# A change to a kernel

A Trainium2 kernel in raw Bass. Each change is traced through the code before it is run; then its result is given, and at the end why.

## The inputs

From the reference program:

~~~python
D_MODEL = 1024
BATCH = 1
SEQ = 512
DEPTH = 1
N_META = 16
BLOCK = 128
PAD = BLOCK - N_META
CHUNK = 64
HG_HEADS = D_MODEL // 128
HG_DK = 128
HG_DV = 128
HG_KDIM = HG_HEADS * HG_DK
HG_WIDTH = HG_HEADS * HG_DV
DA_HEADS = D_MODEL // 128
DA_D = 64
DA_WIDTH = DA_HEADS * 2 * DA_D
ROPE_DIM = DA_D // 4
ROPE_THETA = 500000.0
EPS = 1e-6
PROJ_SIZES = (HG_KDIM, HG_KDIM, HG_WIDTH, HG_WIDTH,
              DA_WIDTH, DA_WIDTH, DA_WIDTH, DA_WIDTH, D_MODEL, D_MODEL)
PROJ_WIDTH = sum(PROJ_SIZES)
kernel_name = "hgrn2_diffattn_gated_hybrid"
_drawn_inputs = setup_inputs
def setup_inputs(seed: int = 0) -> dict:
    key = jax.random.key(seed)
    ks = jax.random.split(key, 14)
    f32 = jnp.float32
    nrm = lambda k, shape, s: jax.random.normal(k, shape, f32) * s
    return {
        "x": nrm(ks[0], (BATCH, SEQ, D_MODEL), 1.0),
        "meta_tokens": nrm(ks[1], (N_META, D_MODEL), 1.0),
        "norm_g": 1.0 + nrm(ks[2], (DEPTH, D_MODEL), 0.02),
        "w_in": nrm(ks[3], (DEPTH, D_MODEL, PROJ_WIDTH), D_MODEL ** -0.5),
        "hg_lb_logits": nrm(ks[4], (DEPTH + 1, HG_KDIM), 0.5),
        "hg_norm_g": 1.0 + nrm(ks[5], (DEPTH, HG_DV), 0.02),
        "da_lambda": nrm(ks[6], (DEPTH, 4, DA_D), 0.1),
        "da_norm_g": 1.0 + nrm(ks[7], (DEPTH, 2 * DA_D), 0.02),
        "w_branch_a": nrm(ks[8], (DEPTH, HG_WIDTH, D_MODEL), HG_WIDTH ** -0.5),
        "w_branch_b": nrm(ks[9], (DEPTH, DA_WIDTH, D_MODEL), DA_WIDTH ** -0.5),
        "w_out": nrm(ks[10], (DEPTH, D_MODEL, D_MODEL), D_MODEL ** -0.5),
        "final_g": 1.0 + nrm(ks[11], (D_MODEL,), 0.02),
    }
def setup_inputs(seed=0):
    import zlib
    import numpy as np
    out = dict(_drawn_inputs(seed))
    spreads = {}
    factors = {'norm_g': 3.44, 'hg_norm_g': 8.0, 'da_norm_g': 8.0, 'final_g': 2.827}
    for name, (base, spread) in spreads.items():
        noise = np.random.default_rng([zlib.crc32(name.encode()), seed]).standard_normal(out[name].shape)
        drawn = base * np.exp(spread * noise) if base else spread * noise
        out[name] = __import__('jax').numpy.asarray(drawn.astype(out[name].dtype))
    for name, factor in factors.items():
        out[name] = (out[name] * factor).astype(out[name].dtype)
    return out
~~~

## The kernel

This version passes the check below. Parts that the changes do not touch are left out, as marked.

~~~python
import numpy as np
import concourse.bass as bass
from concourse import mybir
F32 = mybir.dt.float32
F32R = mybir.dt.float32r
BF16 = mybir.dt.bfloat16
U32 = mybir.dt.uint32
ALU = mybir.AluOpType
ACT = mybir.ActivationFunctionType
AX = mybir.AxisListType
P = 128
D = 1024
SEQ = 512
META = 16
TOK = META + SEQ
KT = D // P
HEADS = D // P
CH = SEQ // P
NT = CH + 1
EPS = 1e-6
LAM_INIT = 0.2
DA_D = 64
SCALE = DA_D ** -0.5
ROPE_DIM = DA_D // 4
ROPE_THETA = 500000.0
NEG = -1e30
LEVELS = [1 << i for i in range(7)]
MASKED = 5
X_ORDER = (0, 1, CH, 2, 3)
HQ, HF, HI, HZ, AQ, AK, AV, AZ, GA, GB = (i * D for i in range(10))
UNIT = 1024
SLOTS = 4
RAW = 2
SECTIONS = 8
COLS = (HF, HQ, AK, AQ, HI, HZ, AV, AZ)
AHEAD = 4
T0 = SECTIONS * HEADS
T_UNITS = 4 * KT
O0 = T0 + T_UNITS
ALL_UNITS = O0 + 8
HG_STEPS = ["l1", "l2", "l4", "l8", "l16", "l32", "l64", "keys", "values", "sums", "out", "turn"]
AT_STEPS = ["s0", "s1", "values", "t0", "s2", "a0", "t1", "a1", "t2", "s3", "a2", "t3", "a3", "turn"]
HG, AT = len(HG_STEPS), len(AT_STEPS)
HG_AT = dict(zip(HG_STEPS, (3, 8, 11, 14, 17, 20, 23, 26, 29, 32, 35, 40)))
AT_AT = dict(zip(AT_STEPS, (22, 26, 29, 31, 32, 34, 37, 39, 42, 44, 46, 52, 54, 60)))
def constants():
    ident = np.eye(P, dtype=np.float32)
    q, k = np.arange(P)[:, None], np.arange(P)[None, :]
    bias = np.where(k <= q, np.float32(0), np.float32(NEG)).astype(np.float32)
    masks = np.zeros((P, MASKED, P // 2), np.uint32)
    s = np.arange(P)[:, None]
    j = np.arange(P // 2)[None, :]
    for i, m in enumerate(LEVELS[:MASKED]):
        t = (j // m) * 2 * m + m + j % m
        masks[:, i, :] = (s // (2 * m) == t // (2 * m)) & (s % (2 * m) < m)
    half = ROPE_DIM // 2
    inv = np.float32(ROPE_THETA) ** (-np.arange(half, dtype=np.float32) * np.float32(2.0) / np.float32(ROPE_DIM))
    ang = np.arange(TOK, dtype=np.float32)[None, :] * inv.astype(np.float32)[:, None]
    cos, sin = np.cos(ang), np.sin(ang)
    rope = np.zeros((P, 2, TOK), np.float32)
    rope[:, 0, :] = 1.0
    for c in (0, DA_D):
        rope[c:c + half, 0], rope[c + half:c + ROPE_DIM, 0] = cos, cos
        rope[c:c + half, 1], rope[c + half:c + ROPE_DIM, 1] = -sin, sin
    return {"c_ident": ident, "c_bias": bias, "c_masks": masks, "c_rope": rope}
def build(nc, x, meta_tokens, norm_g, w_in, lb_logits, hg_norm_g, da_lambda, da_norm_g,
          w_branch_a, w_branch_b, w_out, final_g, c_ident, c_bias, c_masks, c_rope, out):
# ... lines 68 to 73 left out
    def at(name, shape, dt, offset):
        size = int(np.prod(shape[1:])) * (2 if dt == BF16 else 4)
        return nc.alloc_sbuf_tensor_at(name, shape, dt, offset=offset), offset + (size + 31) // 32 * 32
    base = 16512
    uT_hi, o = at("uT_hi", [P, KT, TOK], F32R, base)
# ... lines 79 to 93 left out
    ident_bf, o = at("ident_bf", [P, P], BF16, o)
    bias_bf, o = at("bias_bf", [P, P], BF16, o)
# ... lines 96 to 103 left out
    tg, _ = at("tg", [P, 4, SEQ], F32, region_w)
# ... lines 105 to 124 left out
    qT_lo, o = at("qT_lo", [P, SEQ], F32R, o)
    e1, o = at("e1", [P, 2, TOK], F32, o)
    e2, o = at("e2", [P, 2, TOK], F32, o)
    shuf = e2[:, 1, :]
    vT_a, o = at("vT_a", [P, TOK], F32, o)
    vT_b, o = at("vT_b", [P, TOK], F32, o)
    v_a, o = at("v_a", [P, NT, P], F32, o)
    assert o <= 229344
    lam_in, _ = at("lam_in", [P, 4, DA_D], F32, region_w)
    rows_in, _ = at("rows_in", [2 * HEADS + 2, P], F32, region_w + 4096)
    bias_in, _ = at("bias_in", [P, P], F32, region_w + 8192)
    lam_pr, _ = at("lam_pr", [P, 2, DA_D], F32, region_w + 12288)
    m_hi, o2 = at("m_hi", [P, KT, SEQ], F32R, region_m)
    m_lo, o2 = at("m_lo", [P, KT, SEQ], F32R, o2)
    t_gate, o2 = at("t_gate", [P, 2, SEQ], F32, o2)
    t_m, o2 = at("t_m", [P, 2, SEQ], F32, o2)
    x_res, o3 = at("x_res", [P, CH, D], F32, base)
    g_fin, o3 = at("g_fin", [P, D], F32, o3)
    taken = [0]
    def cols(n):
        taken[0] += n
        return small[:, taken[0] - n:taken[0]]
    lbt = cols(2 * HEADS + 2)
    f_mul, f_neg, f_add, e_0, e_1, e_m = (cols(HEADS) for _ in range(6))
    gain_a, gain_b, neg_lam, lam2, warm = cols(1), cols(1), cols(1), cols(2), cols(NT)
    ss, ms, rstd, half_neg, ss2 = (cols(NT) for _ in range(5))
    mx, nb, lsum, rl, mx2, lsum2 = (cols(2) for _ in range(6))
    ps = nc.alloc_psum_tensor("ps", [P, 8, 512], F32)
    def bank(i):
        return ps[:, i, :]
    B_HG, B_S, B_T, B_A = 3, 4, 6, 7
    PAIR = ps[:, 0:2, 0:TOK // 2]
    def level_bank(e):
        return B_S + 1 if e in (2, 4) else B_HG
    sem = nc.alloc_semaphore
    ident_in, norm_in, meta_in, rows_ready, tables_in = (sem(n) for n in (
        "ident_in", "norm_in", "meta_in", "rows_ready", "tables_in"))
    x_loaded = [sem(f"x_loaded{i}") for i in range(CH)]
    xres_loaded, stored = sem("xres_loaded"), sem("stored")
    w_loaded = [sem(f"w_loaded{i}") for i in range(RAW)]
    slot_free = sem("slot_free")
    hi_ready, lo_ready, w_used = sem("hi_ready"), sem("lo_ready"), sem("w_used")
# ... lines 167 to 171 left out
    dve_own = sem("dve_own")
    k_ready, lvl_ready, lvl_taken = sem("k_ready"), sem("lvl_ready"), sem("lvl_taken")
    hg_done, at_done = sem("hg_done"), sem("at_done")
    ktok_ready, va_ready, st_ready = sem("ktok_ready"), sem("va_ready"), sem("st_ready")
    vb_ready = sem("vb_ready")
# ... lines 177 to 180 left out
    meta_scored = sem("meta_scored")
    nb_ready, exp_done, p_ready, pT_ready = sem("nb_ready"), sem("exp_done"), sem("p_ready"), sem("pT_ready")
    gate_taken, y_taken, m_sum, mhi_ready, mlo_ready = (sem(n) for n in (
        "gate_taken", "y_taken", "m_sum", "mhi_ready", "mlo_ready"))
    o_done, o_taken, o_sq, o_half, o_gained, o_ms, o_rstd, y_left, y_right = (sem(n) for n in (
        "o_done", "o_taken", "o_sq", "o_half", "o_gained", "o_ms", "o_rstd", "y_left", "y_right"))
    def convert_hi(act, u, slot, loads):
        act.wait_ge(w_loaded[slot % RAW], 16 * loads)
        if not isinstance(u, int) or u >= SLOTS:
            act.wait_ge(w_used, u - SLOTS + 1)
        act.activation(w_hi[:, slot, :], w_raw[:, slot % RAW, :], ACT.Copy).then_inc(hi_ready, 1)
    def convert_lo(eng, u, slot):
        eng.wait_ge(hi_ready, u + 1)
        eng.tensor_tensor(w_lo[:, slot, :], w_raw[:, slot % RAW, :], w_hi[:, slot, :].bitcast(F32),
                          ALU.subtract).then_inc(lo_ready, 1)
    def hg(h, step):
        return HG * (h + 1) + HG_STEPS.index(step) + 1
    def atn(h, step):
        return AT * (h + 1) + AT_STEPS.index(step) + 1
    def n_keys(b):
        return META + (b + 1) * P
    block = nc.Block()
    with block:
        @block.sync
        def _(sp):
            def load(u, slot, src):
                if not isinstance(u, int):
                    sp.wait_ge(lo_ready, u - RAW + 1)
                    sp.sem_inc(slot_free, 1)
                elif u >= RAW:
                    sp.wait_ge(lo_ready, u - RAW + 1)
                slot = slot % RAW
                sp.dma_start(w_raw[:, slot, :].rearrange("p (k n) -> p k n", k=src.shape[1]), src) \
                    .then_inc(w_loaded[slot], 16)
            def section(h, s, u, slot):
                load(u, slot, w_in[:, :, bass.ds(h * P + COLS[s], P)])
# ... lines 217 to 261 left out
            for i in range(CH):
                for half, ready in enumerate((y_left, y_right)):
                    sp.wait_ge(ready, i + 1)
                    sp.dma_start(out[i * P:(i + 1) * P, 512 * half:512 * (half + 1)],
                                 y_out[:, i, 512 * half:512 * (half + 1)]).then_inc(stored, 16)
            sp.wait_ge(stored, 16 * 2 * CH)
        @block.gpsimd
# ... lines 269 to 285 left out
        def _(pe):
            def three(dst, w, rhs, start, stop):
                pe.matmul(dst, w[0], rhs[0], start=start, stop=False, skip_group_check=True)
                pe.matmul(dst, w[0], rhs[1], start=False, stop=False, skip_group_check=True)
                return pe.matmul(dst, w[1], rhs[0], start=False, stop=stop, skip_group_check=True)
# ... lines 291 to 321 left out
            def merge_gate(i, ks):
                n = T0 + i
                if ks[0] == 0:
                    pe.wait_ge(lo_ready, n + 1)
                    pe.wait_ge(sec_taken, n - 1)
                for k in ks:
                    w = tuple(a[:, i, k * P:(k + 1) * P] for a in (w_hi, w_lo))
                    rhs = tuple(a[:, k, META:TOK] for a in (uT_hi, uT_lo))
                    last = three(bank(0 if i % 2 == 0 else 2), w, rhs, k == 0, k == KT - 1)
                if ks[-1] == KT - 1:
                    last.then_inc(w_used, 1)
            def half_section(s, half):
                n = (TOK if s == 0 else SEQ) // 2
                dst = PAIR[:, half, :] if s == 0 else bank(2)[:, half * n:(half + 1) * n]
                at_t = half * n + TOK - 2 * n
                pe.wait_ge(lo_ready, s + 1)
                pe.wait_ge(u_ready_lo, (3, NT)[half])
                for k in range(KT):
                    last = three(dst, tuple(a[:, s, k * P:(k + 1) * P] for a in (w_hi, w_lo)),
                                 tuple(a[:, k, at_t:at_t + n] for a in (uT_hi, uT_lo)), k == 0, k == KT - 1)
                if half == 1:
                    last.then_inc(w_used, 1)
# ... lines 344 to 358 left out
            def level(h, e):
                dst = bank(level_bank(e))
                if e == 1:
                    pe.wait_ge(k_ready, h + 1)
                    for c in range(CH):
                        mm = pe.matmul(ps[:, B_HG + c // 2, (c % 2) * 192:(c % 2 + 1) * 192],
                                       kk[:, META + c * P:META + (c + 1) * P], q_1[:, c, :], start=True, stop=True)
                    mm.then_inc(hg_done, 1)
                    return
                pe.wait_ge(lvl_ready, 7 * h + e - 1)
# ... lines 369 to 381 left out
                else:
                    for i in range(CH // 2):
                        second = qq[:, 2 * i * P:2 * (i + 1) * P]
                        mm = pe.matmul(dst[:, i * P:(i + 1) * P].rearrange("p (b m) -> p b m", m=m),
                                       k_first[:, i * P:(i + 1) * P],
                                       second.rearrange("p (b two m) -> p b two m", two=2, m=m)[:, :, 1, :],
                                       start=True, stop=True)
                mm.then_inc(hg_done, 1)
            def keys_token_major(h):
                pe.wait_ge(lvl_ready, 7 * h + 7)
                pe.wait_ge(lvl_taken, 7 * h + 7)
                for c in range(CH - 1):
                    pe.transpose(bank(B_HG)[:, c * P:(c + 1) * P],
                                 kk[:, META + c * P:META + (c + 1) * P], ident[:, :])
                pe.transpose(bank(B_HG)[0:META, (CH - 1) * P:], kk[:, 0:META], ident[:, :]).then_inc(hg_done, 1)
            def values_token_major(vT, b, done):
                for c in range(CH):
                    mm = pe.transpose(bank(b)[:, c * P:(c + 1) * P],
                                      vT[:, META + c * P:META + (c + 1) * P], ident[:, :])
                mm.then_inc(done, 1)
            def state_sums(h):
                pe.wait_ge(va_ready, h + 1)
                g = bank(B_HG)
                for c in range(CH - 1):
                    pe.matmul(g[:, (c + 1) * P:(c + 2) * P], k_tok[:, c, :], v_a[:, c, :], start=True, stop=True)
                pe.matmul(g[:, 0:P], k_tok[:, CH - 1, :], v_a[:, CH, :], start=True, stop=True) \
                    .then_inc(hg_done, 1)
            def outputs(h):
                pe.wait_ge(st_ready, h + 1)
                for c in range(CH):
                    dst = bank(B_HG)[:, c * P:(c + 1) * P]
                    pe.matmul(dst, aa[:, c, :], v_a[:, c, :], start=True, stop=False)
                    mm = pe.matmul(dst, qq[:, c * P:(c + 1) * P], st[:, c, :], start=False, stop=True)
                mm.then_inc(hg_done, 1)
            def turn(h, branch, b, done):
                pe.wait_ge(on_ready, 2 * h + 1 + branch)
                for c in range(CH):
                    mm = pe.transpose(bank(b)[:, c * P:(c + 1) * P], on[:, c, :], ident[:, :])
                mm.then_inc(done, 1)
            def scores(h, b):
                if b == 0:
                    pe.wait_ge(rope_ready, h + 1)
                else:
                    pe.wait_ge(exp_done, 8 * h + 2 * b)
                if b == CH - 1:
                    pe.wait_ge(pT_ready, 4 * h + b)
                n = n_keys(b)
                at_k = 0 if b < CH - 1 else META
                half = [slice(comp * DA_D, (comp + 1) * DA_D) for comp in range(2)]
                q_b = slice(b * P, (b + 1) * P)
                def meta(comp):
                    return pe.matmul(bank(B_T)[:, comp * META:(comp + 1) * META], qT[half[comp], q_b],
                                     kT[half[comp], 0:META], start=True, stop=True)
                passes = ((qT, kT),) if b == 0 else ((qT_hi, kT_hi), (qT_hi, kT_lo), (qT_lo, kT_hi))
                if b == CH - 1:
                    meta(0).then_inc(meta_scored, 1)
                for i, (q, k) in enumerate(passes):
                    for comp in range(2):
                        pe.matmul(bank(B_S + comp)[:, 0:n - at_k], q[half[comp], q_b], k[half[comp], at_k:n],
                                  start=i == 0, stop=False, skip_group_check=True)
                if b == CH - 1:
                    pe.wait_ge(meta_scored, h + 1)
                    meta(1)
                for comp in range(2):
                    mm = pe.matmul(bank(B_S + comp)[:, n - at_k - P:n - at_k], ident_bf[:, :], bias_bf[:, :],
                                   start=False, stop=True, skip_group_check=True)
                mm.then_inc(at_done, 1)
            def turn_probs(h, b):
                pe.wait_ge(p_ready, 4 * h + b + 1)
                p = e1[:, b % 2, :]
                if b == 0:
                    pe.wait_ge(vb_ready, h + 1)
                    pe.transpose(bank(B_T)[0:META, 256:256 + P], vT_b[:, 0:META], ident[:, :])
                else:
                    pe.wait_ge(pT_ready, 4 * h + b)
                for j in range(b + 1):
                    pe.transpose(bank(B_T)[:, j * P:(j + 1) * P], p[:, META + j * P:META + (j + 1) * P],
                                 ident[:, :])
                dst = bank(B_T if b < CH - 1 else B_A)[0:META, 3 * P:]
                pe.transpose(dst, p[:, 0:META], ident[:, :]).then_inc(at_done, 1)
            def attend(h, b):
                pe.wait_ge(pT_ready, 4 * h + b + 1)
                dst = bank(B_A)[:, b * P:(b + 1) * P]
                for j in range(b + 1):
                    pe.matmul(dst, pT[:, j, :], v_b[:, j, :], start=(j == 0), stop=False)
                pe.matmul(dst, pT[:, CH, :], v_b[:, CH, :], start=False, stop=True) \
                    .then_inc(at_done, 1)
            def head(h, last):
                for t in range(SECTIONS * KT):
# ... lines 471 to 508 left out
            def product(u, slot, rhs, dst):
                pe.wait_ge(lo_ready, u + 1)
                for k in range(KT):
                    w = tuple(a[:, slot, k * P:(k + 1) * P] for a in (w_hi, w_lo))
                    last = three(dst, w, tuple(a[:, k, :] for a in rhs), k == 0, k == KT - 1)
                last.then_inc(w_used, 1)
# ... lines 515 to 533 left out
            def project(j, c, t):
                for k in range(2):
                    mt = tuple(a[:, 2 * c + k, t * P:(t + 1) * P] for a in (m_hi, m_lo))
                    ws = tuple(a[:, c, 512 * k:512 * (k + 1)] for a in (w_hi, w_lo))
                    last = three(bank(4 * j + t), mt, ws, c == 0 and k == 0, c == 3 and k == 1)
                return last
# ... lines 540 to 555 left out
        def _(act):
# ... lines 557 to 567 left out
            def square_x(n):
                i = X_ORDER[n]
                m = P if i < CH else META
                act.wait_ge(*((x_loaded[i], 16) if i < CH else (meta_in, 16)))
                if n > 0:
                    act.wait_ge(x_squared, n)
                act.activation(x_sq[0:m, :], x_in[0:m, i, :], ACT.Square, accum_out=ss[0:m, i:i + 1]) \
                    .then_inc(x_squared, 1)
            def turned_x(n):
                i = X_ORDER[n]
                act.wait_ge(x_turned, n + 1)
                if i == CH:
                    act.activation(uT_hi[:, :, 0:META], bank(3)[:, 0:KT * META].rearrange("p (k t) -> p k t", k=KT),
                                   ACT.Copy).then_inc(u_ready_hi, 1)
                    return
                for g in range(2):
                    ins = act.activation(uT_hi[:, 4 * g:4 * g + 4, META + i * P:META + (i + 1) * P],
                                         bank(4 + 2 * (i % 2) + g).rearrange("p (k t) -> p k t", k=4), ACT.Copy)
                ins.then_inc(u_ready_hi, 1)
            square_x(0)
            square_x(1)
# ... lines 589 to 599 left out
            act.wait_ge(v_pre, 4)
            act.activation(lam2, lam2, ACT.Exp).then_inc(a_pre, 1)
            act.wait_ge(v_pre, 7)
            act.activation(e_0, e_0, ACT.Exp).then_inc(a_pre, 1)
            act.activation(e_1, e_1, ACT.Exp).then_inc(a_pre, 1)
            def take(h, s):
                act.wait_ge(w_used, SECTIONS * h + s + 1)
                pair = lambda t: t.rearrange("p (b t) -> p b t", b=2)
                if s == 0:
                    act.wait_ge(hg_done, hg(h - 1, "keys"))
                    act.activation(pair(kk[:, :]), PAIR, ACT.Tanh, scale=0.5).then_inc(sec_taken, 1)
                elif s == 1:
                    act.wait_ge(hg_done, hg(h - 1, "l2"))
                    act.activation(q_1[:, :, 0:P], bank(2).rearrange("p (c t) -> p c t", c=CH), ACT.Copy) \
                        .then_inc(sec_taken, 1)
                elif s == 2:
                    act.wait_ge(at_done, atn(h - 1, "s3"))
                    act.activation(pair(kT[:, :]), PAIR, ACT.Copy).then_inc(sec_taken, 1)
                elif s == 3:
                    act.wait_ge(at_done, atn(h - 1, "s3"))
                    act.activation(qT[:, :], bank(2), ACT.Copy).then_inc(sec_taken, 1)
                elif s == 4:
                    act.wait_ge(hg_done, hg(h - 1, "values"))
                    act.activation(pair(vT_a[:, :]), PAIR, ACT.Copy).then_inc(sec_taken, 1)
                elif s == 6:
                    act.wait_ge(at_done, atn(h - 1, "t0"))
                    act.activation(pair(vT_b[:, :]), PAIR, ACT.Copy).then_inc(sec_taken, 1)
                else:
                    act.wait_ge(gate_ready, 2 * h + (2 if s == 5 else 3))
                    act.activation(th_z[:, :], bank(2), ACT.Tanh, scale=0.5)
                    act.activation(z_g[:, :], bank(2), ACT.Copy, scale=(gain_a if s == 5 else gain_b)) \
                        .then_inc(sec_taken, 1)
            act.wait_ge(g_pre, 5)
            for n in range(AHEAD):
                if n > 0:
                    take(0, n - 1)
                convert_hi(act, n + 3, (n + 3) % SLOTS, (n + 3) // RAW + 1)
            def square(h, branch, b, done, step):
                act.wait_ge(done, step)
                act.activation(sq[:, :, :].rearrange("p c d -> p (c d)"), bank(b), ACT.Square) \
                    .then_inc(o_squared, 1)
            def exps(h, b):
                act.wait_ge(nb_ready, 4 * h + b + 1)
                act.wait_ge(at_done, atn(h - 1, f"t{b + 2}") if b < 2 else atn(h, f"t{b - 2}"))
                n = n_keys(b)
                for comp in range(2):
                    e = (e1, e2)[comp][:, b % 2, :]
                    if b < CH - 1:
                        ins = act.activation(e[:, 0:n], bank(B_S + comp)[:, 0:n], ACT.Exp, bias=nb[:, comp:comp + 1],
                                             scale=SCALE, accum_out=lsum[:, comp:comp + 1])
                    else:
                        act.activation(e[:, 0:META], bank(B_T)[:, comp * META:(comp + 1) * META], ACT.Exp,
                                       bias=nb[:, comp:comp + 1], scale=SCALE, accum_out=lsum2[:, comp:comp + 1])
                        ins = act.activation(e[:, META:n], bank(B_S + comp), ACT.Exp, bias=nb[:, comp:comp + 1],
                                             scale=SCALE, accum_out=lsum[:, comp:comp + 1])
                    ins.then_inc(exp_done, 1)
            def probs_out(h, b):
                act.wait_ge(at_done, atn(h, f"t{b}"))
                if b == 0:
                    act.activation(v_b[0:META, CH, :], bank(B_T)[0:META, 256:256 + P], ACT.Copy)
                act.activation(pT[:, 0:b + 1, :].rearrange("p j q -> p (j q)"), bank(B_T)[:, 0:(b + 1) * P], ACT.Copy)
                act.activation(pT[0:META, CH, :], bank(B_T if b < CH - 1 else B_A)[0:META, 3 * P:], ACT.Copy) \
                    .then_inc(pT_ready, 1)
            def values_out(h, b, v, done, step, ready):
                act.wait_ge(done, step)
                act.activation(v[:, 0:CH, :].rearrange("p c d -> p (c d)"), bank(b), ACT.Copy).then_inc(ready, 1)
            def rotated_hi(h, n):
                act.wait_ge(rotated, 2 * h + n + 1)
                act.activation((kT_hi, qT_hi)[n][:, :], (kT, qT)[n][:, :], ACT.Copy).then_inc(rothi_ready, 1)
            def split_hi(h, branch):
                act.wait_ge(og_ready, 2 * h + 3 + branch)
                act.activation((oa_hi, ob_hi)[branch][:, bass.ds(h, 1), :].rearrange("p a t -> p (a t)"),
                               og[:, :], ACT.Copy).then_inc(oghi_ready, 1)
            def head(h, last):
                def period(p):
                    if p == 0:
                        take(h, 3)
                    elif p <= SECTIONS - AHEAD:
                        take(h, p + 3)
                    elif not last:
                        take(h + 1, p - 5)
                    else:
                        gate_out(p - 5)
                def conv(p):
                    convert_hi(act, SECTIONS * h + 7 + p, (7 + p) % SLOTS, SECTIONS // RAW * h + (7 + p) // RAW + 1)
                period(0)
                rotated_hi(h, 0)
                period(1)
                period(2)
                rotated_hi(h, 1)
                conv(0)
                exps(h, 0)
                period(3)
                conv(1)
                act.wait_ge(hg_done, hg(h, "keys"))
                act.activation(k_tok[:, 0:CH - 1, :].rearrange("p c d -> p (c d)"), bank(B_HG)[:, 0:(CH - 1) * P],
                               ACT.Copy)
                act.activation(k_tok[0:META, CH - 1, :], bank(B_HG)[0:META, (CH - 1) * P:], ACT.Copy) \
                    .then_inc(ktok_ready, 1)
                exps(h, 1)
                values_out(h, B_T, v_b, at_done, atn(h, "values"), vb_ready)
                values_out(h, B_HG, v_a, hg_done, hg(h, "values"), va_ready)
                probs_out(h, 0)
                period(4)
                conv(2)
                exps(h, 2)
                square(h, 0, B_HG, hg_done, hg(h, "out"))
                conv(3)
                probs_out(h, 1)
                period(5)
                conv(4)
                probs_out(h, 2)
                split_hi(h, 0)
                exps(h, 3)
                conv(5)
                period(6)
                conv(6)
                probs_out(h, 3)
                square(h, 1, B_A, at_done, atn(h, "a3"))
                period(7)
                conv(7)
                split_hi(h, 1)
            def gate_out(i):
                act.wait_ge(w_used, T0 + i + 1)
                if i == 0:
                    act.wait_ge(on_ready, 2 * HEADS - 1)
                act.activation(tg[:, i, :], bank(0 if i % 2 == 0 else 2), ACT.Tanh, scale=0.5) \
                    .then_inc(sec_taken, 1)
            with act.Fori(0, HEADS - 1) as h:
                head(h, False)
            head(HEADS - 1, True)
            gate_out(3)
            def merge_hi(d):
                act.wait_ge(m_sum, d + 1)
                act.activation(m_hi[:, bass.ds(d, 1), :].rearrange("p a t -> p (a t)"), t_m[:, 0, :], ACT.Copy,
                               scale=0.5).then_inc(mhi_ready, 1)
            def ahead(u, at_u, loads):
                convert_hi(act, u, at_u % SLOTS, loads)
# ... lines 738 to 757 left out
            def square_out(j, t):
                act.wait_ge(o_taken, CH * j + t + 1)
                if j + t > 0:
                    act.wait_ge(o_sq, CH * j + t)
                act.activation(y_sq[:, :], y_out[:, t, 512 * j:512 * (j + 1)], ACT.Square,
                               accum_out=(ss, ss2)[j][:, t:t + 1]).then_inc(o_sq, 1)
            def finish_left(t):
                act.wait_ge(o_gained, t + 1)
                act.wait_ge(o_rstd, t + 1)
                act.activation(y_out[:, t, 0:512], y_out[:, t, 0:512], ACT.Copy, scale=rstd[:, t:t + 1]) \
                    .then_inc(y_left, 1)
# ... lines 769 to 774 left out
        def _(dve):
            own = [0]
            def pre(ins):
                own[0] += 1
                ins.then_inc(v_pre, 1)
                return own[0]
            def norm_x(n):
                i = X_ORDER[n]
                m = P if i < CH else META
                dve.wait_ge(x_rstd, n + 1)
                if n == 0:
                    dve.wait_ge(norm_in, 16)
                dve.scalar_tensor_tensor(x_in[0:m, i, :], x_in[0:m, i, :], rstd[0:m, i:i + 1], g_in[0:m, :],
                                         ALU.mult, ALU.mult).then_inc(x_normed, 1)
            def mean_x(n):
                i = X_ORDER[n]
                m = P if i < CH else META
                dve.wait_ge(x_squared, n + 1)
                dve.tensor_scalar(ms[0:m, i:i + 1], ss[0:m, i:i + 1], 1.0 / D, EPS, ALU.mult, ALU.add) \
                    .then_inc(x_ms, 1)
            def turned_x(n):
                i = X_ORDER[n]
                dve.wait_ge(u_ready_hi, n + 1)
                if i == CH:
                    dve.tensor_tensor(uT_lo[:, :, 0:META], bank(3)[:, 0:KT * META].rearrange("p (k t) -> p k t", k=KT),
                                      uT_hi[:, :, 0:META].bitcast(F32), ALU.subtract).then_inc(u_ready_lo, 1)
                    return
                for g in range(2):
                    lo, hi = (a[:, 4 * g:4 * g + 4, META + i * P:META + (i + 1) * P] for a in (uT_lo, uT_hi))
                    ins = dve.tensor_tensor(lo, bank(4 + 2 * (i % 2) + g).rearrange("p (k t) -> p k t", k=4),
                                            hi.bitcast(F32), ALU.subtract)
                ins.then_inc(u_ready_lo, 1)
            mean_x(0)
            mean_x(1)
# ... lines 809 to 862 left out
            OWN = 52
            def head(h):
                count = [0]
                def chained():
                    dve.wait_ge(dve_own, OWN * h + count[0])
                def mark(ins):
                    count[0] += 1
                    ins.then_inc(dve_own, 1)
                def chain(ins):
                    mark(ins)
                    chained()
                def conv(p):
                    convert_lo(dve, SECTIONS * h + 7 + p, (7 + p) % SLOTS)
                def gate(branch):
                    dve.wait_ge(sec_taken, SECTIONS * h + 6 + 2 * branch)
                    dve.scalar_tensor_tensor((gate_a, gate_b)[branch][:, :], th_z[:, :], 1.0, z_g[:, :], ALU.add,
                                             ALU.mult).then_inc(gate_ready, 1)
                first_products = ps[:, B_HG:B_HG + 2, 0:384].rearrange("p b (c t) -> p b c t", c=2)
                def next_level(m):
# ... lines 882 to 902 left out
                    if beside:
                        chained()
                        ins = dve.tensor_copy(
                            k_first.rearrange("p (b m) -> p b m", m=2 * m),
                            kk[:, META:].rearrange("p (b two m) -> p b two m", two=2, m=2 * m)[:, :, 0, :])
                    ins.then_inc(lvl_ready, 1)
                    if m == 1:
                        for b in range(2):
# ... lines 911 to 915 left out
                def take_level(e):
                    src = bank(level_bank(e))
                    m = LEVELS[e - 1]
                    if e <= MASKED:
                        for c in range(CH):
                            dst = aa[:, c, :].rearrange("p (b two m) -> p b two m", two=2, m=m)[:, :, 1, :]
                            got = src[:, c * 64:(c + 1) * 64] if e > 1 else first_products[:, c // 2, c % 2, P:]
                            ins = dve.copy_predicated(dst, masks[:, e - 1, :].rearrange("p (b m) -> p b m", m=m),
                                                      got.rearrange("p (b m) -> p b m", m=m))
                        ins.then_inc(lvl_taken, 1)
                        return
                    if m == 64:
                        dve.tensor_copy(v_a[0:META, CH, :], src[0:META, 256:256 + P])
                    for j in range(P // m):
                        c, s = divmod(2 * m * j, P)
                        ins = dve.tensor_copy(
                            aa[s:s + m, c:CH:2, s + m:s + 2 * m],
                            src[j * m:(j + 1) * m, 0:2 * P].rearrange("p (i t) -> p i t", i=2)[:, :, j * m:(j + 1) * m])
                    ins.then_inc(lvl_taken, 1)
                def step_level(e):
                    next_level(LEVELS[e - 1])
                    take_level(e)
                def norm(branch, b):
                    dve.wait_ge(o_squared, 2 * h + branch + 1)
                    chain(dve.tensor_reduce(ss[:, 0:CH], sq[:, :, :], AX.X, ALU.add))
                    dve.tensor_scalar(ms[:, 0:CH], ss[:, 0:CH], 1.0 / P, EPS, ALU.mult, ALU.add) \
                        .then_inc(ms_ready, 1)
                    dve.wait_ge(rstd_ready, 2 * h + branch + 1)
                    r = rstd[:, 0:CH].rearrange("p (c a) -> p c a", a=1).to_broadcast([P, CH, P])
                    dve.tensor_tensor(on[:, :, :], bank(b).rearrange("p (c d) -> p c d", c=CH), r,
                                      ALU.mult).then_inc(on_ready, 1)
                def gated(branch):
                    dve.wait_ge(*((hg_done, hg(h, "turn")) if branch == 0 else (at_done, atn(h, "turn"))))
                    dve.wait_ge(oghi_ready, 2 * h + branch + 2)
                    dve.tensor_tensor(og[:, :], bank((B_HG, B_T)[branch]), (gate_a, gate_b)[branch][:, :], ALU.mult) \
                        .then_inc(og_ready, 1)
                def split_lo(branch):
                    hi, lo = ((oa_hi, oa_lo), (ob_hi, ob_lo))[branch]
                    dve.wait_ge(oghi_ready, 2 * h + branch + 3)
                    at_h = bass.ds(h, 1)
                    dve.tensor_tensor(lo[:, at_h, :].rearrange("p a t -> p (a t)"), og[:, :],
                                      hi[:, at_h, :].rearrange("p a t -> p (a t)").bitcast(F32), ALU.subtract) \
                        .then_inc(oglo_ready, 1)
                def swap_pairs(t):
                    swap = [i + 8 if i < 8 else i - 8 if i < 16 else i for i in range(32)]
                    mark(dve.stream_shuffle(shuf[:, 0:t.shape[1]], t, swap))
                def turn_pairs(t, lo):
                    n = t.shape[1]
                    chained()
                    dve.tensor_tensor(t, t, rope[:, 0, lo:lo + n], ALU.mult)
                    mark(dve.tensor_tensor(shuf[:, 0:n], shuf[:, 0:n], rope[:, 1, lo:lo + n], ALU.mult))
                def add_pairs(t):
                    chained()
                    return dve.tensor_tensor(t, t, shuf[:, 0:t.shape[1]], ALU.add)
                def rotated_lo(n):
                    dve.wait_ge(rothi_ready, 2 * h + n + 1)
                    return dve.tensor_tensor((kT_lo, qT_lo)[n][:, :], (kT, qT)[n][:, :],
                                             (kT_hi, qT_hi)[n][:, :].bitcast(F32), ALU.subtract)
                def row_max(b):
                    n = min(n_keys(b), 512)
                    dve.wait_ge(at_done, atn(h, f"s{b}"))
                    if b == CH - 1:
                        dve.tensor_reduce(mx2, bank(B_T)[:, 0:2 * META].rearrange("p (c n) -> p c n", c=2), AX.X,
                                          ALU.max)
                    chain(dve.tensor_reduce(mx, ps[:, B_S:B_S + 2, 0:n], AX.X, ALU.max))
                    if b == CH - 1:
                        chain(dve.tensor_tensor(mx, mx, mx2, ALU.max))
                    dve.tensor_scalar(nb, mx, -SCALE, None, ALU.mult).then_inc(nb_ready, 1)
                def probs(b):
                    n = n_keys(b)
                    a1, a2 = e1[:, b % 2, 0:n], e2[:, b % 2, 0:n]
                    dve.wait_ge(exp_done, 8 * h + 2 * b + 2)
                    if b == CH - 1:
                        chain(dve.tensor_tensor(lsum, lsum, lsum2, ALU.add))
                    chain(dve.reciprocal(rl, lsum))
                    dve.tensor_tensor(rl[:, 1:2], rl[:, 1:2], neg_lam, ALU.mult)
                    chain(dve.tensor_scalar(a1, a1, rl[:, 0:1], None, ALU.mult))
                    dve.scalar_tensor_tensor(a1, a2, rl[:, 1:2], a1, ALU.mult, ALU.add).then_inc(p_ready, 1)
                hcol = bass.ds(h, 1)
                dve.wait_ge(sec_taken, SECTIONS * h + 2)
                dve.wait_ge(hg_done, hg(h - 1, "out"))
                dve.tensor_scalar(f[:, :], kk[:, :], f_mul[:, hcol], f_add[:, hcol], ALU.mult, ALU.add)
                chain(dve.tensor_scalar(kk[:, :], kk[:, :], f_neg[:, hcol], f_mul[:, hcol], ALU.mult, ALU.add))
                odd = q_1[:, :, 0:P].rearrange("p c (b two) -> p c b two", two=2)[:, :, :, 1]
                dve.tensor_tensor(q_1[:, :, P:], odd,
                                  f[:, META:].rearrange("p (c b two) -> p c b two", c=CH, two=2)[:, :, :, 1],
                                  ALU.mult).then_inc(k_ready, 1)
                dve.wait_ge(sec_taken, SECTIONS * h + 3)
                mark(dve.tensor_tensor(qq[:, :].rearrange("p (c t) -> p c t", c=CH), q_1[:, :, 0:P],
                                       f[:, META:].rearrange("p (c t) -> p c t", c=CH), ALU.mult))
                swap_pairs(kT[:, :])
                turn_pairs(kT[:, :], 0)
                dve.wait_ge(sec_taken, SECTIONS * h + 4)
                step_level(1)
                add_pairs(kT[:, :]).then_inc(rotated, 1)
                step_level(2)
                rotated_lo(0)
                swap_pairs(qT[:, :])
                step_level(3)
                turn_pairs(qT[:, :], META)
                step_level(4)
                add_pairs(qT[:, :]).then_inc(rotated, 1)
                step_level(5)
                rotated_lo(1).then_inc(rope_ready, 1)
                step_level(6)
                conv(0)
                row_max(0)
                step_level(7)
                probs(0)
                conv(1)
                row_max(1)
                probs(1)
                gate(0)
                dve.wait_ge(hg_done, hg(h, "sums"))
                chain(dve.tensor_copy(st[:, 0, :], bank(B_HG)[:, 0:P]))
                for c in range(CH - 1):
                    ins = dve.scalar_tensor_tensor(st[:, c + 1, :], st[:, c, :], t_of[128][:, c:c + 1],
                                                   bank(B_HG)[:, (c + 1) * P:(c + 2) * P], ALU.mult, ALU.add)
                    if c < CH - 2:
                        chain(ins)
                    else:
                        ins.then_inc(st_ready, 1)
                row_max(2)
                conv(2)
                norm(0, B_HG)
                conv(3)
                probs(2)
                gated(0)
                conv(4)
                gate(1)
                row_max(3)
                split_lo(0)
                probs(3)
                conv(5)
                conv(6)
                norm(1, B_A)
                conv(7)
                gated(1)
                split_lo(1)
                assert count[0] <= OWN, count
                if count[0] < OWN:
                    dve.sem_inc(dve_own, OWN - count[0])
            with dve.Fori(0, HEADS - 1) as h:
                head(h)
            head(HEADS - 1)
            def merge(d, last_u, gates, banks):
                dve.wait_ge(mlo_ready, d) if not isinstance(d, int) or d > 0 else None
                for b in range(2):
                    dve.wait_ge(w_used, last_u + b)
                    dve.scalar_tensor_tensor(t_m[:, b, :], gates[:, b, :], 1.0, bank(banks + b),
                                             ALU.add, ALU.mult).then_inc(y_taken, 1)
                dve.wait_ge(y_taken, 2 * d + 2)
                dve.tensor_tensor(t_m[:, 0, :], t_m[:, 0, :], t_m[:, 1, :], ALU.add).then_inc(m_sum, 1)
            def merge_lo(d):
                dve.wait_ge(mhi_ready, d + 1)
                at_d = bass.ds(d, 1)
                dve.scalar_tensor_tensor(m_lo[:, at_d, :].rearrange("p a t -> p (a t)"), t_m[:, 0, :], 0.5,
                                         m_hi[:, at_d, :].rearrange("p a t -> p (a t)").bitcast(F32),
                                         ALU.mult, ALU.subtract).then_inc(mlo_ready, 1)
# ... lines 1075 to 1093 left out
            def add_x(j, t):
                if (j, t) == (0, CH - 1):
                    dve.wait_ge(w_used, O0 + 4)
                else:
                    dve.wait_ge(o_done, t + 1 if j == 0 else CH + t)
                dve.tensor_tensor(y_out[:, t, 512 * j:512 * (j + 1)], bank(4 * j + t),
                                  x_res[:, t, 512 * j:512 * (j + 1)], ALU.add).then_inc(o_taken, 1)
            def gain_left(t):
                dve.wait_ge(o_sq, t + 1)
                dve.tensor_scalar(ss[:, t:t + 1], ss[:, t:t + 1], 1.0 / D, EPS, ALU.mult, ALU.add) \
                    .then_inc(o_half, 1)
                dve.tensor_tensor(y_out[:, t, 0:512], y_out[:, t, 0:512], g_fin[:, 0:512], ALU.mult) \
                    .then_inc(o_gained, 1)
            def mean(t):
                dve.wait_ge(o_half, t + 1)
                dve.wait_ge(o_sq, CH + t + 1)
                dve.scalar_tensor_tensor(ms[:, t:t + 1], ss2[:, t:t + 1], 1.0 / D, ss[:, t:t + 1], ALU.mult,
                                         ALU.add).then_inc(o_ms, 1)
            def finish_right(t):
                dve.wait_ge(o_rstd, t + 1)
                dve.scalar_tensor_tensor(y_out[:, t, 512:], y_out[:, t, 512:], rstd[:, t:t + 1], g_fin[:, 512:],
                                         ALU.mult, ALU.mult).then_inc(y_right, 1)
# ... lines 1116 to 1123 left out
_INS = ["x", "meta_tokens", "norm_g", "w_in", "hg_lb_logits", "hg_norm_g", "da_lambda", "da_norm_g",
        "w_branch_a", "w_branch_b", "w_out", "final_g"]
def kernel(**inputs):
# ... lines 1127 to 1132 left out
    for name, a in laid.items():
        arrays[f"in_{name}"] = a
        args.append(nc.dram_tensor(f"in_{name}", a.shape, mybir.dt.from_np(a.dtype), kind="ExternalInput").ap())
    args.append(nc.dram_tensor("out_0", (1, SEQ, D), F32, kind="ExternalOutput").ap())
# ... lines 1137 to 1140 left out
~~~

## The check

Each version is built for the chip and then run in the instruction-level simulator with its race detector on. The run must end, and the outputs must be finite and agree with the reference within bounds. A version can fail by a data race, a semaphore race, a deadlock, NaN or inf, wrong values, a read of memory that it has not written, or a refusal by the build. The simulator fills memory that was never written with NaN and refuses most reads of bytes that still belong to an earlier tile. The race detector takes semaphore waits and drains, with what follows from them, as order. Queue order serves between TensorE's matmuls and transposes, except in the row-tile case below; on another engine it does not order a compute instruction's write after an earlier compute instruction's read, whatever the distance. It also counts as data races, when nothing orders them, two engines on one PSUM bank and 32-partition quadrant, reads included; two matmuls from different row tiles of one tiling mode into one bank and quadrant; and two Pool instructions in which different Q7 cores both read or both write the same 16 partitions, the cores being counted from each operand's start partition. A wait on an engine's compute instruction covers its earlier compute instructions. Most reads of SBUF or PSUM bytes last written under another tensor's name are refused, padding included.

## Change 1, to the kernel above

~~~diff
--- before.py
+++ after.py
@@ -42,7 +42,7 @@
 AT_STEPS = ["s0", "s1", "values", "t0", "s2", "a0", "t1", "a1", "t2", "s3", "a2", "t3", "a3", "turn"]
 HG, AT = len(HG_STEPS), len(AT_STEPS)
 HG_AT = dict(zip(HG_STEPS, (3, 8, 11, 14, 17, 20, 23, 26, 29, 32, 35, 40)))
-AT_AT = dict(zip(AT_STEPS, (22, 26, 29, 31, 32, 34, 37, 39, 42, 44, 46, 52, 54, 60)))
+AT_AT = dict(zip(AT_STEPS, (22, 22, 29, 31, 32, 34, 37, 39, 42, 44, 46, 52, 54, 60)))
 def constants():
     ident = np.eye(P, dtype=np.float32)
     q, k = np.arange(P)[:, None], np.arange(P)[None, :]
@@ -148,7 +148,8 @@
     f_mul, f_neg, f_add, e_0, e_1, e_m = (cols(HEADS) for _ in range(6))
     gain_a, gain_b, neg_lam, lam2, warm = cols(1), cols(1), cols(1), cols(2), cols(NT)
     ss, ms, rstd, half_neg, ss2 = (cols(NT) for _ in range(5))
-    mx, nb, lsum, rl, mx2, lsum2 = (cols(2) for _ in range(6))
+    mx, nb, lsum, rl = (cols(4) for _ in range(4))
+    mx2, lsum2 = cols(2), cols(2)
     ps = nc.alloc_psum_tensor("ps", [P, 8, 512], F32)
     def bank(i):
         return ps[:, i, :]
@@ -197,6 +198,8 @@
         return HG * (h + 1) + HG_STEPS.index(step) + 1
     def atn(h, step):
         return AT * (h + 1) + AT_STEPS.index(step) + 1
+    def s_from(b):
+        return n_keys(0) if b == 1 else 0
     def n_keys(b):
         return META + (b + 1) * P
     block = nc.Block()
@@ -421,8 +424,9 @@
             def scores(h, b):
                 if b == 0:
                     pe.wait_ge(rope_ready, h + 1)
-                else:
+                elif b > 1:
                     pe.wait_ge(exp_done, 8 * h + 2 * b)
+                at_s = s_from(b)
                 if b == CH - 1:
                     pe.wait_ge(pT_ready, 4 * h + b)
                 n = n_keys(b)
@@ -437,15 +441,19 @@
                     meta(0).then_inc(meta_scored, 1)
                 for i, (q, k) in enumerate(passes):
                     for comp in range(2):
-                        pe.matmul(bank(B_S + comp)[:, 0:n - at_k], q[half[comp], q_b], k[half[comp], at_k:n],
-                                  start=i == 0, stop=False, skip_group_check=True)
+                        pe.matmul(bank(B_S + comp)[:, at_s:at_s + n - at_k], q[half[comp], q_b],
+                                  k[half[comp], at_k:n], start=i == 0 and b != 1, stop=False, skip_group_check=True)
+                if b == 0:
+                    return
                 if b == CH - 1:
                     pe.wait_ge(meta_scored, h + 1)
                     meta(1)
-                for comp in range(2):
-                    mm = pe.matmul(bank(B_S + comp)[:, n - at_k - P:n - at_k], ident_bf[:, :], bias_bf[:, :],
-                                   start=False, stop=True, skip_group_check=True)
-                mm.then_inc(at_done, 1)
+                for done in ((0, 1) if b == 1 else (b,)):
+                    end = s_from(done) + n_keys(done) - at_k
+                    for comp in range(2):
+                        mm = pe.matmul(bank(B_S + comp)[:, end - P:end], ident_bf[:, :], bias_bf[:, :],
+                                       start=False, stop=True, skip_group_check=True)
+                mm.then_inc(at_done, 2 if b == 1 else 1)
             def turn_probs(h, b):
                 pe.wait_ge(p_ready, 4 * h + b + 1)
                 p = e1[:, b % 2, :]
@@ -639,19 +647,21 @@
                 act.activation(sq[:, :, :].rearrange("p c d -> p (c d)"), bank(b), ACT.Square) \
                     .then_inc(o_squared, 1)
             def exps(h, b):
-                act.wait_ge(nb_ready, 4 * h + b + 1)
+                act.wait_ge(nb_ready, 4 * h + max(b, 1) + 1)
                 act.wait_ge(at_done, atn(h - 1, f"t{b + 2}") if b < 2 else atn(h, f"t{b - 2}"))
                 n = n_keys(b)
                 for comp in range(2):
                     e = (e1, e2)[comp][:, b % 2, :]
+                    at_c = comp + 2 * (b == 1)
+                    bias, total = nb[:, at_c:at_c + 1], lsum[:, at_c:at_c + 1]
                     if b < CH - 1:
-                        ins = act.activation(e[:, 0:n], bank(B_S + comp)[:, 0:n], ACT.Exp, bias=nb[:, comp:comp + 1],
-                                             scale=SCALE, accum_out=lsum[:, comp:comp + 1])
+                        ins = act.activation(e[:, 0:n], bank(B_S + comp)[:, s_from(b):s_from(b) + n], ACT.Exp, bias=bias,
+                                             scale=SCALE, accum_out=total)
                     else:
                         act.activation(e[:, 0:META], bank(B_T)[:, comp * META:(comp + 1) * META], ACT.Exp,
-                                       bias=nb[:, comp:comp + 1], scale=SCALE, accum_out=lsum2[:, comp:comp + 1])
-                        ins = act.activation(e[:, META:n], bank(B_S + comp), ACT.Exp, bias=nb[:, comp:comp + 1],
-                                             scale=SCALE, accum_out=lsum[:, comp:comp + 1])
+                                       bias=bias, scale=SCALE, accum_out=lsum2[:, comp:comp + 1])
+                        ins = act.activation(e[:, META:n], bank(B_S + comp), ACT.Exp, bias=bias, scale=SCALE,
+                                             accum_out=total)
                     ins.then_inc(exp_done, 1)
             def probs_out(h, b):
                 act.wait_ge(at_done, atn(h, f"t{b}"))
@@ -689,6 +699,7 @@
                 rotated_hi(h, 1)
                 conv(0)
                 exps(h, 0)
+                exps(h, 1)
                 period(3)
                 conv(1)
                 act.wait_ge(hg_done, hg(h, "keys"))
@@ -696,7 +707,6 @@
                                ACT.Copy)
                 act.activation(k_tok[0:META, CH - 1, :], bank(B_HG)[0:META, (CH - 1) * P:], ACT.Copy) \
                     .then_inc(ktok_ready, 1)
-                exps(h, 1)
                 values_out(h, B_T, v_b, at_done, atn(h, "values"), vb_ready)
                 values_out(h, B_HG, v_a, hg_done, hg(h, "values"), va_ready)
                 probs_out(h, 0)
@@ -974,23 +984,30 @@
                 def row_max(b):
                     n = min(n_keys(b), 512)
                     dve.wait_ge(at_done, atn(h, f"s{b}"))
+                    if b == 1:
+                        dve.tensor_reduce(mx[:, 0:2], ps[:, B_S:B_S + 2, 0:n_keys(0)], AX.X, ALU.max)
+                        chain(dve.tensor_reduce(mx[:, 2:4], ps[:, B_S:B_S + 2, n_keys(0):n_keys(0) + n], AX.X, ALU.max))
+                        dve.tensor_scalar(nb, mx, -SCALE, None, ALU.mult).then_inc(nb_ready, 2)
+                        return
                     if b == CH - 1:
                         dve.tensor_reduce(mx2, bank(B_T)[:, 0:2 * META].rearrange("p (c n) -> p c n", c=2), AX.X,
                                           ALU.max)
-                    chain(dve.tensor_reduce(mx, ps[:, B_S:B_S + 2, 0:n], AX.X, ALU.max))
+                    chain(dve.tensor_reduce(mx[:, 0:2], ps[:, B_S:B_S + 2, 0:n], AX.X, ALU.max))
                     if b == CH - 1:
-                        chain(dve.tensor_tensor(mx, mx, mx2, ALU.max))
-                    dve.tensor_scalar(nb, mx, -SCALE, None, ALU.mult).then_inc(nb_ready, 1)
-                def probs(b):
-                    n = n_keys(b)
-                    a1, a2 = e1[:, b % 2, 0:n], e2[:, b % 2, 0:n]
+                        chain(dve.tensor_tensor(mx[:, 0:2], mx[:, 0:2], mx2, ALU.max))
+                    dve.tensor_scalar(nb[:, 0:2], mx[:, 0:2], -SCALE, None, ALU.mult).then_inc(nb_ready, 1)
+                def weights(b):
                     dve.wait_ge(exp_done, 8 * h + 2 * b + 2)
                     if b == CH - 1:
-                        chain(dve.tensor_tensor(lsum, lsum, lsum2, ALU.add))
-                    chain(dve.reciprocal(rl, lsum))
-                    dve.tensor_tensor(rl[:, 1:2], rl[:, 1:2], neg_lam, ALU.mult)
-                    chain(dve.tensor_scalar(a1, a1, rl[:, 0:1], None, ALU.mult))
-                    dve.scalar_tensor_tensor(a1, a2, rl[:, 1:2], a1, ALU.mult, ALU.add).then_inc(p_ready, 1)
+                        chain(dve.tensor_tensor(lsum[:, 0:2], lsum[:, 0:2], lsum2, ALU.add))
+                    n = 4 if b == 1 else 2
+                    chain(dve.reciprocal(rl[:, 0:n], lsum[:, 0:n]))
+                    chain(dve.tensor_scalar(rl[:, 1:n:2], rl[:, 1:n:2], neg_lam, None, ALU.mult))
+                def probs(b):
+                    n, at_c = n_keys(b), 2 * (b == 1)
+                    a1, a2 = e1[:, b % 2, 0:n], e2[:, b % 2, 0:n]
+                    chain(dve.tensor_scalar(a1, a1, rl[:, at_c:at_c + 1], None, ALU.mult))
+                    dve.scalar_tensor_tensor(a1, a2, rl[:, at_c + 1:at_c + 2], a1, ALU.mult, ALU.add).then_inc(p_ready, 1)
                 hcol = bass.ds(h, 1)
                 dve.wait_ge(sec_taken, SECTIONS * h + 2)
                 dve.wait_ge(hg_done, hg(h - 1, "out"))
@@ -1019,11 +1036,11 @@
                 rotated_lo(1).then_inc(rope_ready, 1)
                 step_level(6)
                 conv(0)
-                row_max(0)
+                row_max(1)
                 step_level(7)
+                conv(1)
+                weights(1)
                 probs(0)
-                conv(1)
-                row_max(1)
                 probs(1)
                 gate(0)
                 dve.wait_ge(hg_done, hg(h, "sums"))
@@ -1039,12 +1056,14 @@
                 conv(2)
                 norm(0, B_HG)
                 conv(3)
+                weights(2)
                 probs(2)
                 gated(0)
                 conv(4)
                 gate(1)
                 row_max(3)
                 split_lo(0)
+                weights(3)
                 probs(3)
                 conv(5)
                 conv(6)
~~~

### Trace

1. Hunks in order.
- `AT_AT`: "s1" moves from 26 to 22, level with "s0".
- `mx, nb, lsum, rl` go from 2 to 4 columns of `small`; `mx2, lsum2` stay at 2.
- New `s_from(b)`: 144 for b = 1, else 0.
- `scores`: b = 1 loses its `exp_done` wait, writes at column 144 of banks 4 and 5 and never uses start; b = 0 returns without bias or increment; b = 1 adds both biases and 2 to `at_done`.
- `exps`: blocks 0 and 1 wait for one `nb_ready` value; block 1 uses columns 2:4 of `nb` and `lsum`.
- ACT `head`: `exps(h, 1)` moves ahead of `period(3)`.
- DVE `row_max(1)` covers both blocks; `probs` is split into `weights` and `probs`.
- DVE `head`: `row_max(0)` goes, `row_max(1)` takes its place, `conv(1)` comes before `weights(1)`; `weights(2)` and `weights(3)` are added.

2. PSUM columns. `n_keys` is 144, 272, 400, 528. Block 0 takes 0:144 and block 1 takes 144:416 of a 512-column bank, so both fit. The biases in s1 use `end = s_from(done) + n_keys(done) - at_k` with `at_k = 0`: 144 gives 16:144 and 416 gives 288:416, the last 128 keys of each block. For b = 2, end is 400; for b = 3 it is 528 - 16 = 512, as before.

3. Does block 1 add onto old contents, its passes having `start=i == 0 and b != 1`, always False? Block 0 has one pass, `((qT, kT),)`, with start=True, once per bank. The Trainium skill's PSUM page says such a matmul clears the written bits of the whole 2 KiB bank on the quadrants it writes. `q_b` is 128 wide, so all four quadrants are covered. Columns 144:416 then have clear bits: the first of block 1's three passes overwrites, the next two add, and the bias adds. Block 0's bits at 0:144 remain set, since no start follows before its bias, which adds. This needs s0 to be issued before s1. Both have slot 22; PE `head` is left out, so how it dispatches two steps in one slot is not visible. The dict order is s0, s1.

4. Are the operands of s1 ready without the removed wait? s0 waits `rope_ready, h + 1`, incremented by `rotated_lo(1)`. That DVE instruction follows `rotated_lo(0)` and waits `rothi_ready` for both ACT conversions, so `qT_hi, kT_hi, kT_lo, qT_lo` are all written. s1 follows on PE.

5. Are banks 4 and 5 free beyond column 144? `level_bank` uses 5 for e = 2 and 4, and the first products use banks 3 and 4; DVE takes these in `step_level` 1 to 4, before `rope_ready`. The previous head's `exps(h-1, 3)` is covered by `weights(3)` waiting `exp_done`, also earlier on DVE. Afterwards s2 waits `exp_done, 8*h + 4`, which is both blocks' exponentials (2 each). Those follow `row_max(1)` through `nb_ready`, so s2 cannot meet either reader.

6. `at_done` for h = 0: s1 raises 14 to 16, with atn(0,"s0") = 15 and atn(0,"s1") = 16. `row_max(1)` waits 16. "values" makes 17, t0 makes 18 = atn(0,"t0"). Later totals agree.

7. `nb_ready`: `row_max(1)` adds 2, the other two add 1, making 4 per head. Head 0: exps 0 and 1 wait 2, exps 2 waits 3, exps 3 waits 4. For h = 3 they wait 14, 14, 15, 16 from a base of 12. For h = 7 they wait 30, 30, 31, 32 from 28. One engine increments it in order.

8. Does the earlier `exps(h, 1)` hit `shuf = e2[:, 1, :]`? DVE's last use for the rotation is `add_pairs(qT[:, :])`, before `row_max(1)`; ACT's `nb_ready` wait covers it. The readers of `e1[:, 1]` from head h-1 are `probs(3)`, earlier on DVE, and PE's t3, waited for through `atn(h - 1, "t3")`. Ordered.

9. Small columns, write after read. `row_max(1)` writes mx 0:2 unmarked, then chains the reduction into 2:4; the wait covers both, so `nb` is made from four written values. `row_max(2)` rewrites `mx[:, 0:2]` and `nb[:, 0:2]` after `weights(1)` has chained and waited `exp_done` 8h+4. `row_max(3)` comes after `weights(2)` with 8h+6. ACT's rewrite of `lsum[:, 0:2]` in `exps(2)` waits for `row_max(2)`, after `weights(1)`'s chained reciprocal. `weights(2)` rewrites `rl[:, 0:2]` after `probs(0)`'s last read; the chain in `probs(1)` covers that. `weights(3)` follows `probs(2)` with the chain in `row_max(3)` between.

10. Legality of `rl[:, 1:n:2]`: for n = 4 columns 1 and 3, for n = 2 column 1, fp32 in place with `neg_lam` as a [P, 1] scalar, chained after the reciprocal. The Vector engine takes such an operand. `lsum[:, 2:4]` is written by block 1's `accum_out` before `exp_done` reaches 8h+4. Both are sound.

11. Does the new order close a cycle? DVE `conv(0)` needs ACT `conv(0)`, which stands before `exps(h, 0)`. `row_max(1)` needs PE slot 22, whose `rope_ready` is already posted. l64 at 23 waits `lvl_ready` 7h+6, from `step_level(6)`. ACT then does exps 0 and 1, `period(3)` (w_used 8h+7) and `conv(1)`. DVE `step_level(7)` needs l64; `conv(1)` needs ACT `conv(1)`; `weights(1)` needs exps already issued ahead of that. PE "keys" waits `step_level(7)`, t0 at 31 waits `probs(0)`, s2 at 32 waits `exp_done`. Each wait points backwards as far as the printed lines show.

12. `dve_own` budget. Removed: one chain with `row_max(0)`. Formerly `probs` had 2 per block plus 1, 9 in all; now `weights` has 2+2+3 = 7 and `probs` 4, 11 in all. The net is +1. Printed marks now come to 6 before the levels, 3 for `st`, 2 in `norm`, 4 in `row_max`, 11 here: 26. `next_level` is partly left out; `count[0] <= OWN` holds if it adds at most 26 over seven levels, not settled by the print.

13. Columns of `small`: 18 + 48 + 10 + 25 + 12 = 113 before, 121 now. Its allocation is left out, so whether its width holds 121 is not visible.

14. Weighing. No fault is certain. Left-out lines carry three risks: the dispatch of two steps in slot 22, the mark budget and the width of `small`. The riskiest new access is block 1's accumulation without start at columns 144:416, closed by block 0's `start=i == 0 and b != 1` clearing the whole bank first. The forecast is a pass; were a failure to come, a build refusal over the budget or width is the likeliest.

Verdict before the run: it passes the check (chance of passing: 82 in 100).

### Result

The version passed the check. It also gave the right result on a Trainium2 chip.

## Why change 1 passed

A near version failed with a data race:

~~~text
PsumBankConflict: PSUM bank conflict (core 0): DVE READ(ps) and the earlier PE WRITE(ps) both use PSUM bank 4, partitions 0-31, and nothing orders them: the earlier instruction is PE instruction #356 and engine DVE is only synchronized with PE instructions through #355.
Prior Instruction I-815 :  PE Matmult out=[dt.float32@ps_set+2336:[[4096, 128], [1, 128]]] in=[dt.bfloat16@bias_bf_65_set:[[128, 128], [1, 128]], dt.bfloat16@ident_bf_64_set:[[128, 128], [1, 128]]] start_tensor_calc=False stop_tensor_calc=True tile_size=(128, 128) tile_position=(0, 0) 
[cut]
~~~

From that version to this one (the hunks that bear on the fault; 6 others are left out):

~~~diff
--- before.py
+++ after.py
@@ -453,5 +454,5 @@
                         mm = pe.matmul(bank(B_S + comp)[:, end - P:end], ident_bf[:, :], bias_bf[:, :],
                                        start=False, stop=True, skip_group_check=True)
-                    mm.then_inc(at_done, 1)
+                mm.then_inc(at_done, 2 if b == 1 else 1)
             def turn_probs(h, b):
                 pe.wait_ge(p_ready, 4 * h + b + 1)
@@ -982,21 +985,28 @@
                     n = min(n_keys(b), 512)
                     dve.wait_ge(at_done, atn(h, f"s{b}"))
+                    if b == 1:
+                        dve.tensor_reduce(mx[:, 0:2], ps[:, B_S:B_S + 2, 0:n_keys(0)], AX.X, ALU.max)
+                        chain(dve.tensor_reduce(mx[:, 2:4], ps[:, B_S:B_S + 2, n_keys(0):n_keys(0) + n], AX.X, ALU.max))
+                        dve.tensor_scalar(nb, mx, -SCALE, None, ALU.mult).then_inc(nb_ready, 2)
+                        return
                     if b == CH - 1:
                         dve.tensor_reduce(mx2, bank(B_T)[:, 0:2 * META].rearrange("p (c n) -> p c n", c=2), AX.X,
                                           ALU.max)
-                    chain(dve.tensor_reduce(mx, ps[:, B_S:B_S + 2, s_from(b):s_from(b) + n], AX.X, ALU.max))
+                    chain(dve.tensor_reduce(mx[:, 0:2], ps[:, B_S:B_S + 2, 0:n], AX.X, ALU.max))
                     if b == CH - 1:
-                        chain(dve.tensor_tensor(mx, mx, mx2, ALU.max))
-                    dve.tensor_scalar(nb, mx, -SCALE, None, ALU.mult).then_inc(nb_ready, 1)
-                def probs(b):
-                    n = n_keys(b)
-                    a1, a2 = e1[:, b % 2, 0:n], e2[:, b % 2, 0:n]
+                        chain(dve.tensor_tensor(mx[:, 0:2], mx[:, 0:2], mx2, ALU.max))
+                    dve.tensor_scalar(nb[:, 0:2], mx[:, 0:2], -SCALE, None, ALU.mult).then_inc(nb_ready, 1)
+                def weights(b):
                     dve.wait_ge(exp_done, 8 * h + 2 * b + 2)
                     if b == CH - 1:
-                        chain(dve.tensor_tensor(lsum, lsum, lsum2, ALU.add))
-                    chain(dve.reciprocal(rl, lsum))
-                    dve.tensor_tensor(rl[:, 1:2], rl[:, 1:2], neg_lam, ALU.mult)
-                    chain(dve.tensor_scalar(a1, a1, rl[:, 0:1], None, ALU.mult))
-                    dve.scalar_tensor_tensor(a1, a2, rl[:, 1:2], a1, ALU.mult, ALU.add).then_inc(p_ready, 1)
+                        chain(dve.tensor_tensor(lsum[:, 0:2], lsum[:, 0:2], lsum2, ALU.add))
+                    n = 4 if b == 1 else 2
+                    chain(dve.reciprocal(rl[:, 0:n], lsum[:, 0:n]))
+                    chain(dve.tensor_scalar(rl[:, 1:n:2], rl[:, 1:n:2], neg_lam, None, ALU.mult))
+                def probs(b):
+                    n, at_c = n_keys(b), 2 * (b == 1)
+                    a1, a2 = e1[:, b % 2, 0:n], e2[:, b % 2, 0:n]
+                    chain(dve.tensor_scalar(a1, a1, rl[:, at_c:at_c + 1], None, ALU.mult))
+                    dve.scalar_tensor_tensor(a1, a2, rl[:, at_c + 1:at_c + 2], a1, ALU.mult, ALU.add).then_inc(p_ready, 1)
                 hcol = bass.ds(h, 1)
                 dve.wait_ge(sec_taken, SECTIONS * h + 2)
@@ -1027,9 +1037,9 @@
                 step_level(6)
                 conv(0)
-                row_max(0)
+                row_max(1)
                 step_level(7)
+                conv(1)
+                weights(1)
                 probs(0)
-                conv(1)
-                row_max(1)
                 probs(1)
                 gate(0)
~~~

The easiest place to break is banks 4 and 5, now shared by blocks 0 and 1. In the near version `mm.then_inc(at_done, 1)` stood inside the `done` loop, so block 0's biases raised "s0" while block 1's biases were still to come. There `row_max(0)` waited only for "s0".

The message matches. Element 2336 is 4·512 + 288: bank 4, column 288, the start of block 1's bias at 288:416. That write is PE instruction #356. DVE is synchronized only through #355, likely block 0's last bias. The DVE read is likely the max reduction of `row_max(0)`; the message prints only its engine and `ps`.

Disjoint columns give no protection. The message, the check's text and the Trainium skill's PSUM page agree that two engines collide by bank and 32-partition quadrant, not by address.

The passing version posts once, after the last bias: `mm.then_inc(at_done, 2 if b == 1 else 1)`. `row_max(1)` replaces `row_max(0)` and waits for "s1", so both reductions follow every write of s0 and s1. Before the change, s1 waited on `exp_done`, which kept its writes behind block 0's readers. PE's next writes to banks 4 and 5, in s2, still wait `exp_done, 8 * h + 2 * b`.

The trace in hindsight. The forecast was right. Step 6 decided it with "`row_max(1)` waits 16", that is both blocks' biases; step 5 closed the far side through s2's wait. Neither says that two engines in one bank collide across disjoint columns, and step 14 named the accumulation without start as the riskiest access instead; the near run failed elsewhere.

Step 12, "6 before the levels": 4 marks precede `step_level(1)`; the 2 for `qT` fall between later levels. The sum of 26 stands.

Steps 3, 12 and 13 rested on left-out lines: the dispatch in slot 22, the marks of `next_level` and the width of `small`. The pass settles all three for this build; the correct chip run is reported separately.

To carry over. When two score blocks are packed into one PSUM bank and the wait between them is removed, check that the reader's semaphore is raised only after the last matmul into that bank for either block; separate columns do not keep two engines apart.
